# A change to a kernel

A Trainium2 kernel in raw Bass for eight cores. Each change is traced through the code before it is run; then its result is given, and at the end why.

## The inputs

From the reference program:

~~~python
D_MODEL = 1024
BATCH = 16
SEQ = 2048
DEPTH = 1
HEAD_DIM = 64
HEADS_PER_GROUP = 8
DILATED_GROUPS = ((128, 1), (512, 4), (2048, 16))
N_ATTN_HEADS = HEADS_PER_GROUP * len(DILATED_GROUPS)
ATTN_QKV_WIDTH = N_ATTN_HEADS * HEAD_DIM
ATTN_OUT_WIDTH = HEADS_PER_GROUP * HEAD_DIM
N_FOURIER_GROUPS = 4
FOURIER_GROUP_DIM = 128
FOURIER_WIDTH = N_FOURIER_GROUPS * FOURIER_GROUP_DIM
D_FF = 4 * D_MODEL
NUM_BUCKETS = 32
REL_MAX_DISTANCE = 1024
Q_OFF = 0
K_OFF = Q_OFF + ATTN_QKV_WIDTH
V_OFF = K_OFF + ATTN_QKV_WIDTH
F_OFF = V_OFF + ATTN_QKV_WIDTH
GA_OFF = F_OFF + FOURIER_WIDTH
GF_OFF = GA_OFF + D_MODEL
IN_WIDTH = GF_OFF + D_MODEL
DEEPNORM_ALPHA = (2 * DEPTH) ** 0.25
DEEPNORM_BETA = (8 * DEPTH) ** -0.25
LN_EPS = 1e-5
NEG_INF = -1e30
def setup_inputs(seed: int = 0) -> dict:
    key = jax.random.key(seed)
    ks = jax.random.split(key, 16)
    f32 = jnp.float32
    nrm = lambda k, shape, scale: jax.random.normal(k, shape, f32) * scale
    return {
        "x": nrm(ks[0], (BATCH, SEQ, D_MODEL), 1.0),
        "rel_bias": nrm(ks[1], (NUM_BUCKETS, N_ATTN_HEADS), 0.1),
        "w_in": nrm(ks[2], (DEPTH, D_MODEL, IN_WIDTH), D_MODEL ** -0.5),
        "w_fourier_out": nrm(ks[3], (DEPTH, FOURIER_WIDTH, D_MODEL), DEEPNORM_BETA * FOURIER_WIDTH ** -0.5),
        "w_attn_out": nrm(ks[4], (DEPTH, ATTN_OUT_WIDTH, D_MODEL), DEEPNORM_BETA * ATTN_OUT_WIDTH ** -0.5),
        "w_out": nrm(ks[5], (DEPTH, D_MODEL, D_MODEL), DEEPNORM_BETA * D_MODEL ** -0.5),
        "ln1_g": 1.0 + nrm(ks[6], (DEPTH, D_MODEL), 0.02),
        "ln1_b": nrm(ks[7], (DEPTH, D_MODEL), 0.02),
        "w_up": nrm(ks[8], (DEPTH, D_MODEL, D_FF), D_MODEL ** -0.5),
        "b_up": nrm(ks[9], (DEPTH, D_FF), 0.02),
        "w_down": nrm(ks[10], (DEPTH, D_FF, D_MODEL), DEEPNORM_BETA * D_FF ** -0.5),
        "b_down": nrm(ks[11], (DEPTH, D_MODEL), 0.02),
        "ln2_g": 1.0 + nrm(ks[12], (DEPTH, D_MODEL), 0.02),
        "ln2_b": nrm(ks[13], (DEPTH, D_MODEL), 0.02),
    }
~~~

## The kernel

This version passes the check below. Parts that the changes do not touch are left out, as marked.

~~~python
import numpy as np
import ml_dtypes
import concourse.bass as bass
import concourse.mybir as mybir
from concourse.bass_utils import run_bass_kernel_spmd
F32 = mybir.dt.float32
BF16 = mybir.dt.bfloat16
AF = mybir.ActivationFunctionType
ALU = mybir.AluOpType
NCORES = 8
S = 2048
D = 1024
# ... lines 13 to 29 left out
    __slots__ = ("eng", "fn", "deps", "dma", "sem", "val", "signal", "idx")
class KB:
# ... lines 32 to 42 left out
    def op(self, eng, fn, reads=(), writes=(), dma=False, is_out=False, after=()):
        o = Op()
        o.eng, o.fn, o.dma, o.signal, o.idx = eng, fn, dma, False, self.n
# ... lines 46 to 91 left out
    def emit(self):
# ... lines 93 to 126 left out
        with nc.Block() as block:
            @block.sync
            def _(eng):
                run("sp", eng)
            @block.scalar
            def _(eng):
                run("act", eng)
            @block.vector
            def _(eng):
                run("dve", eng)
            @block.gpsimd
            def _(eng):
                run("pool", eng)
            @block.tensor
            def _(eng):
                run("pe", eng)
class Mem:
# ... lines 144 to 146 left out
    def at(self, name, start, nbytes, nres=1):
# ... lines 148 to 167 left out
    def free(self, *names):
        for nm in names:
            hit = [reg for reg in self.regions if reg[4] == nm and reg[3]]
            assert len(hit) == 1, nm
            hit[0][3] = False
    def view(self, off, dtype, shape, parts=128, p0=0):
# ... lines 174 to 197 left out
def build(debug=None, nseq=NSEQ):
    nc = bass.Bass("TRN2", target_bir_lowering=False)
    kb = KB(nc)
    mem = Mem(nc)
# ... lines 202 to 215 left out
    dft_d = din("dft", [2, 2, 128, 8, 512], BF16)
    c1024_d = din("c1024", [1, S], BF16)
# ... lines 218 to 221 left out
    vecb_d = din("vecb", [128, 5, D])
# ... lines 223 to 228 left out
    bank_free = list(range(8))
    def next_bank():
        i = bank_free.pop(0)
        return banks[i], bres[i]
    def bfree(br):
        i = bres.index(br)
        assert i not in bank_free
        bank_free.append(i)
    cur = [0]
    def const(name, dtype, shape, nres=1):
# ... lines 239 to 247 left out
    alt, alt_r = const("alt", BF16, [2])
    wfc, wfc_r = const("wfc", BF16, [8, 516], nres=8)
# ... lines 250 to 254 left out
    def place(s, name, dtype, shape, off, parts=128, nres=1):
        n = 1
        for s_ in shape:
            n *= s_
        nb = n * (4 if dtype == F32 else 2)
        assert off + nb <= TOT, name
        a = BASE + (off if s % 2 == 0 else TOT - off - nb)
        return mem.view(a, dtype, shape, parts), mem.at(name, a, nb, nres)
    def dma(eng, out, in_, reads=(), writes=(), is_out=False, after=()):
        return kb.op(eng, lambda e: e.dma_start(out=out, in_=in_), reads, writes, dma=True, is_out=is_out, after=after)
# ... lines 265 to 271 left out
    def evac_copy(out, in_, reads, writes, scale=None, eng=None):
        if eng is None:
            eng = ("act", "dve")[evac_rr[0] % 2]
            evac_rr[0] += 1
        if eng == "act":
            if scale is None:
                return kb.op("act", lambda e: e.activation(out=out, in_=in_, func=AF.Copy), reads, writes)
            return kb.op("act", lambda e: e.activation(out=out, in_=in_, func=AF.Copy, scale=scale), reads, writes)
        if scale is None:
            return kb.op("dve", lambda e: e.tensor_copy(out=out, in_=in_), reads, writes)
        return kb.op("dve", lambda e: e.tensor_scalar(out=out, in0=in_, scalar1=scale, scalar2=None, op0=ALU.mult),
                     reads, writes)
    def mm(out, lhsT, rhs, start, stop, reads, writes, skip=False):
        if skip:
            return kb.op("pe", lambda e: e.matmul(out, lhsT, rhs, start=start, stop=stop, skip_group_check=True),
                         reads, writes)
        return kb.op("pe", lambda e: e.matmul(out, lhsT, rhs, start=start, stop=stop), reads, writes)
    class Ring:
        def __init__(self, n, nbuf, load):
            self.n, self.nbuf, self.load, self.nxt = n, nbuf, load, 0
        def need(self, k):
            lim = min(self.n - 1, k + self.nbuf - 1)
            while self.nxt <= lim:
                self.load(self.nxt, self.nxt % self.nbuf)
                self.nxt += 1
# ... lines 297 to 305 left out
    def emit_scratch_casts(n):
        for _ in range(n):
# ... lines 308 to 310 left out
    den_s = nc.dram_tensor("den_s", [1, 2 * S], F32).ap()
    rden_s = nc.dram_tensor("rden_s", [1, 2 * S], F32).ap()
    den_sr = [Res("den_s")]
    rden_sr = [Res("rden_s")]
    class _Stop(Exception):
        pass
# ... lines 317 to 323 stand in the diff
        q = Seq()
        q.xT, q.xT_r = place(s, "xT", BF16, [8, S], 0, nres=5)
        q.wv, q.wv_r = place(s, "wv", BF16, [2, 8, 512], 32768, nres=2)
        q.wqk, q.wqk_r = place(s, "wqk", BF16, [2, 2, 8, 128], 65536, nres=2)
        q.tab, q.tab_r = place(s, "tab", BF16, [3, 1024], 73728, nres=3)
# ... lines 329 to 335 stand in the diff
        q.wv_ring = Ring(3, 2, lambda k, b: dma("pool", q.wv[:, b], wv_d[k], after=q.gate, writes=[q.wv_r[b]]))
        q.tab_ring = Ring(12, 3, load_tab)
        q.jobs = [lambda: q.wv_ring.load(0, 0), lambda: load_x(0, 0, 256, [q.xT_r[0]]),
                  lambda: load_x(0, 256, 512, [q.xT_r[4]]), lambda: load_x(1, 0, 512, [q.xT_r[1]]),
                  lambda: q.wqk_ring.load(0, 0), lambda: load_x(2, 0, 512, [q.xT_r[2]]),
                  lambda: load_x(3, 0, 512, [q.xT_r[3]]), lambda: q.tab_ring.load(0, 0),
# ... lines 342 to 348 left out
    if True:
        def run_seq(s):
            q_ = nxt_q.pop(s)
            xT, xT_r = q_.xT, q_.xT_r
            wv, wv_r, wv_ring = q_.wv, q_.wv_r, q_.wv_ring
            wqk, wqk_r, wqk_ring = q_.wqk, q_.wqk_r, q_.wqk_ring
# ... lines 355 to 363 stand in the diff
            def wfc_steps():
                kb.op("dve", lambda e: e.memset(wfc[:, :, 260:516:64], 0.0), writes=wfc_r)
                for dc in range(8):
                    bk, br = next_bank()
                    for j in range(4):
                        mm(bk[:, j * 128:(j + 1) * 128], wft[:, j, dc * 128:(dc + 1) * 128],
                           ccsc[:, 0:128], j == 0, True, wft_r + ccsc_r, [br], skip=True)
                        if j == 3:
                            def ev(bk=bk, br=br, dc=dc):
                                v = bk[:, :].rearrange("p (j n) -> p j n", j=4)
                                evac_copy(wfc[:, dc, 0:256].rearrange("p (j n) -> p j n", j=4),
                                          v[:, :, 0:64], [br], [wfc_r[dc]], eng="act")
                                evac_copy(wfc[:, dc, 256:260].unsqueeze(2), v[:, :, 64:65], [br], [wfc_r[dc]],
                                          eng="act")
                                evac_copy(wfc[:, dc, 260:516].rearrange("p (j n) -> p j n", j=4)[:, :, 1:64],
                                          v[:, :, 65:128], [br], [wfc_r[dc]], eng="act")
                                bfree(br)
                            late.append(ev)
                        yield
            late = []
# ... lines 384 to 386 left out
            def v_chunk_steps(g, d, nkc, c, eng):
                seg, kc = c // nkc, c % nkc
                t0 = (128 * kc) * d + seg
                if len(bank_free) < 2:
                    run_late()
                bk, br = next_bank()
                for dc in range(8):
                    if d == 1:
                        lhsT = xT[:, dc, t0:t0 + 128]
                        xres = [xT_r[0 if t0 < 256 else 4]] if t0 < 512 else [xT_r[t0 // 512]]
                    elif d == 4:
                        lhsT = xT[:, dc, t0:t0 + 509:4]
                        xres = xr_of(kc)
                    else:
                        lhsT = xT[:, dc, seg:S:16]
                        xres = xT_r
# ... lines 403 to 410 stand in the diff
                        else:
                            late.append(ev)
                    yield
            qk, qk_r = place(s, "qk", BF16, [2, 2, S], 132864, nres=4)
            def proj_block(k, which, tq, eng):
                d = GROUPS[pairs[k][1]][1]
                wb = k % 2
                if len(bank_free) < 2:
                    run_late()
                bk, br = next_bank()
                for dc in range(8):
                    mm(bk[:, :], wqk[:, wb, which, dc, :], xT[:, dc, tq * 512:(tq + 1) * 512],
                       dc == 0, dc == 7, xr_of(tq) + [wqk_r[wb]], [br])
                    if dc == 7:
                        dst = qk[:, wb, which, :].rearrange("p (r l) -> p r l", r=d)[
                            :, :, tq * 512 // d:(tq + 1) * 512 // d]
                        src = bk[:, :].rearrange("p (m r) -> p r m", r=d)
                        def ev(dst=dst, src=src, bk=bk, br=br, which=which):
                            evac_copy(dst, src, [br], [qk_r[wb * 2 + which]],
                                      scale=(0.125 if which == 0 else None), eng=eng)
                            bfree(br)
                        if eng is None:
                            ev()
                        else:
                            late.append(ev)
                    yield
            def run_late():
# ... lines 438 to 444 stand in the diff
                        pass
                    run_late()
                for t2 in ((), (0, 1), (2,), (3,))[tq]:
                    for which in range(2):
                        for _ in proj_block(0, which, t2, None):
                            pass
            if s == 0:
# ... lines 452 to 458 stand in the diff
            acc0, acc0_r = place(s, "acc0", F32, [2, S], 149248, parts=65, nres=2)
# ... lines 460 to 472 stand in the diff
            def norm_dma(pp_):
                acc, acc_r = accs[pp_ % 2]
                dma("sp", den_s, acc[64:65, :, :].rearrange("o e t -> o (e t)"), reads=acc_r, writes=den_sr)
                dma("sp", rd, den_s.rearrange("o (p j) -> (o p) j", j=32), reads=den_sr, writes=rd_r)
            def norm_rec():
                kb.op("dve", lambda e: e.reciprocal(out=rd, in_=rd), rd_r, rd_r)
                dma("sp", rden_s.rearrange("o (p j) -> (o p) j", j=32), rd, reads=rd_r, writes=rden_sr)
                dma("sp", rbc.rearrange("p e t -> p (e t)"), rden_s.to_broadcast([64, 2 * S]), reads=rden_sr, writes=rbc_r)
# ... lines 481 to 493 stand in the diff
                wqk_ring.need(k)
                for which in range(2):
                    for tq in range(4):
                        for _ in proj_block(k, which, tq, eng):
                            yield
            def v_steps(g, eng=None):
                d = GROUPS[g][1]
                wv_ring.need(g)
                ones_col(g)
# ... lines 503 to 508 stand in the diff
                        yield
# ... lines 510 to 530 stand in the diff
                        kT = qk[b0:b0 + 64, wb, 1, :]
                        qkres = [qk_r[wb * 2], qk_r[wb * 2 + 1]]
                        visits = []
                        for c in range(16):
                            seg, kc = c // nkc, c % nkc
                            qa, qb = max(0, 128 * kc - 64), min(L, 128 * kc + 192)
# ... lines 537 to 541 left out
                            visits.append((c, seg * L + qa, qb - qa, j0, bank_i, bcol))
# ... lines 543 to 575 left out
                        for (c, q0, w, j0, bank_i, bcol) in visits:
                            pos = q0
                            while pos < q0 + w:
                                ot = pos // 512
                                end = min(q0 + w, (ot + 1) * 512)
                                pieces.append((bank_i, c, ot, pos, end, bcol + pos - q0))
                                total[ot] += 1
                                pos = end
                        queue = []
                        cur = [0, 0, None]
                        def emit_pv(bi, pb, pend):
                            for pc in pieces:
                                if pc[0] == bi:
                                    queue.append(pc + (pb,))
                            while cur[0] < 4:
                                ot = cur[0]
                                ready = [pc for pc in queue if pc[2] == ot]
                                if not ready:
                                    break
                                for pc in ready:
                                    queue.remove(pc)
                                    (b_, c, o_, pos, end, pcol, pb_) = pc
                                    if cur[2] is None:
                                        if not bank_free:
# ... lines 600 to 625 stand in the diff
                                pend.append(merge)
                                cur[0] += 1
                                cur[1], cur[2] = 0, None
                        return nb, emit_qk, emit_exp, emit_pv
                    heads = [make_head(0), make_head(1)]
                    items = [(hd, bi) for bi in range(heads[0][0]) for hd in heads]
                    def qk_pair(ii):
                        gens = [it[0][1](it[1]) for it in items[ii:ii + 2]]
# ... lines 634 to 636 left out
                                    gens.remove(gn)
                    qk_pair(0)
                    dense = dense_for(pair_i)
                    per = NDENSE[pair_i] // len(items)
# ... lines 641 to 648 stand in the diff
                        pb = pt_cnt[0] % 5
                        pt_cnt[0] += 1
                        it[0][2](it[1], pb)
                        for fn in late:
                            fn()
                        late.clear()
                        for mfn in pend:
                            mfn()
# ... lines 657 to 669 stand in the diff
                            next(dense, None)
                        if last is not None:
                            last[0][0][3](last[0][1], last[1], pend)
                        last = (it, pb)
                    for _ in dense:
                        pass
                    for fn in late:
                        fn()
                    late.clear()
                    last[0][0][3](last[0][1], last[1], pend)
                    for mfn in pend:
                        mfn()
                    if s == 0 and pair_i == 3:
# ... lines 683 to 770 stand in the diff
                    evac_copy(psb[:, sb_, :], pb[m][0][:, :], [pb[m][1]], [psb_r[sb_]], eng="act")
                    bfree(pb[m][1])
                for m in range(2):
                    sb_ = 2 * kt + m
# ... lines 775 to 802 stand in the diff
            wout, wout_r = place(s, "wout", BF16, [8, D], 151552)
            wup, wup_r = place(s, "wup", BF16, [2, 8, 512], 102400, nres=2)
            dma("sp", wout, wout_s, reads=wout_sr, writes=wout_r)
# ... lines 806 to 826 stand in the diff
            def ln_fin(sb):
                kb.op("dve", lambda e: e.bn_aggr(
                    out=st[:, sb, 12:14], in_=st[:, sb, 0:12].rearrange("p (a b) -> p a b", a=2)),
                    [st_r[sb]], [st_r[sb]])
                kb.op("dve", lambda e: e.tensor_scalar(
                    out=st[:, sb, 13:14], in0=st[:, sb, 13:14], scalar1=EPS, scalar2=None, op0=ALU.add),
# ... lines 833 to 836 left out
            def nbias(sb):
                kb.op("dve", lambda e: e.scalar_tensor_tensor(
                    out=st[:, sb, 15:16], in0=st[:, sb, 12:13], scalar=-1.0, in1=st[:, sb, 14:15],
                    op0=ALU.mult, op1=ALU.mult), [st_r[sb]], [st_r[sb]])
# ... lines 841 to 892 left out
            def ln2_norm(tq, sub, w):
# ... lines 894 to 907 left out
                kb.op("pool", lambda e: e.tensor_tensor(
                    out=R[:, w:1024], in0=R[:, w:1024], in1=vecb[:, VG2, w:1024], op=ALU.mult),
                    [Rr[0], vecb_r[VG2]], Rr)
                kb.op("pool", lambda e: e.tensor_tensor(
                    out=R[:, w:1024], in0=R[:, w:1024], in1=vecb[:, VB2, w:1024], op=ALU.add),
                    [Rr[0], vecb_r[VB2]], Rr)
                stores.append((lambda dst, srcap, rs: lambda: dma("sp", dst, srcap, reads=rs, is_out=True))(
                    out_d[s, tok, :], R[:, :], Rr))
            for dc in range(8):
                wg_ring.need(dc)
                emit_scratch_casts(1)
# ... lines 919 to 927 stand in the diff
                    for af in range(2):
                        bk, br = next_bank()
                        for kc in range(8):
                            mm(bk[:, :], wgt[:, af, kc, :], xT[:, kc, cs], kc == 0, kc == 7,
                               xr_of(tq) + [wgt_r[af]], [br])
                        kb.op("act", (lambda bk, gbuf, af: lambda e: e.activation(
                            out=gts[:, gbuf, af, :], in_=bk[:, :], func=AF.Sigmoid))(bk, gbuf, af),
                            [br], [gts_r[gbuf * 2 + af]])
                        bfree(br)
# ... lines 937 to 943 stand in the diff
                    bfree(bra)
# ... lines 945 to 951 stand in the diff
                    bfree(brf)
                    kb.op("dve", (lambda gbuf, dc, cs: lambda e: e.tensor_tensor(
                        out=mergedT[:, dc, cs], in0=t12[:, 0, :], in1=t12[:, 1, :], op=ALU.add))(gbuf, dc, cs),
                        [t12_r[0], t12_r[1]], [mergedT_r[dc if dc < 7 else 7 + tq]])
# ... lines 956 to 959 left out
            if debug is not None and debug[0] == "mergedT" and s == 0:
                finish_debug(mergedT, mergedT_r)
            mem.free("xT", "attnT", "reft", "wao", "wfo", "wgB", "gts", "t12")
# ... lines 963 to 970 stand in the diff
            wdx = []
            VC, VG2, VB2 = range(3)
            def load_vecb():
                for q in range(3):
                    dma("sp", vecb[:, q], vecb_d[:, 2 + q, :], writes=[vecb_r[q]])
                kb.op("dve", lambda e: e.scalar_tensor_tensor(
                    out=vecb[:, VC], in0=vb1, scalar=ALPHA, in1=vecb[:, VC], op0=ALU.mult, op1=ALU.add),
                    vb1_r + [vecb_r[VC]], [vecb_r[VC]])
            def up_fg(tq, fg):
                k = tq * 8 + fg
                wup_ring.need(k)
# ... lines 982 to 1118 left out
def host_inputs(x, rel_bias, w_in, w_fourier_out, w_attn_out, w_out, ln1_g, ln1_b, w_up, b_up, w_down, b_down,
# ... lines 1120 to 1122 left out
    Q, K_, V_, F_, GA, GF = 0, 1536, 3072, 4608, 5120, 6144
    def tile_w(w):
        return np.ascontiguousarray(w.reshape(8, 128, -1).transpose(1, 0, 2))
    wqk = np.stack([np.stack([tile_w(w_in[:, Q + 128 * p:Q + 128 * (p + 1)]),
# ... lines 1127 to 1140 left out
    wdn = np.ascontiguousarray(wd.reshape(4, 8, 128, 2, 512).transpose(3, 0, 2, 1, 4)).reshape(8, 128, 8, 512)
    rb = np.asarray(rel_bias, f32)
    i = np.arange(128)[:, None]
    j = np.arange(256)[None, :]
    rel = i - j + 64
# ... lines 1146 to 1152 stand in the diff
            t_ = np.where(valid, rb[bk, 8 * g + 2 * pp_ + e2], f32(NEG))
            if d == 16:
                tab[k, :, 128 * e2:128 * e2 + 128] = t_[:, 64:192]
            else:
                tab[k, :, 512 * e2:512 * e2 + 512] = np.tile(t_, (1, 2))
    n = np.arange(S, dtype=np.int64)
    ang = 2.0 * np.pi * ((n[:, None] * n[None, :]) % S).astype(np.float64) / S
    cs = np.stack([np.cos(ang), np.sin(ang)]) / np.sqrt(S)
    c1024 = np.ascontiguousarray(cs[0, S // 2:S // 2 + 1, :]).astype(ml_dtypes.bfloat16)
    dft = cs[:, :S // 2, :S // 2].reshape(2, 8, 128, 2, 512).transpose(3, 0, 2, 1, 4)
    alt = np.repeat(cs[0, :128, S // 2:S // 2 + 1], 2, axis=1).astype(ml_dtypes.bfloat16)
    dft = np.ascontiguousarray(dft).astype(ml_dtypes.bfloat16)
# ... lines 1165 to 1169 left out
    def pp(v):
# ... lines 1171 to 1199 left out
~~~

## The check

Each version is built for the chip and then run in the instruction-level simulator with its race detector on. The run must end, and the outputs must be finite and agree with the reference within bounds. A version can fail by a data race, a semaphore race, a deadlock, NaN or inf, wrong values, a read of memory that it has not written, or a refusal by the build. The simulator fills memory that was never written with NaN and refuses most reads of bytes that still belong to an earlier tile.

## Change 1, to the kernel above

~~~diff
--- before.py
+++ after.py
@@ -317,7 +317,8 @@
     def finish_debug(ap, rs):
         dma("sp", dbg_d, ap, reads=rs, is_out=True)
         raise _Stop()
-    pair_order = [4 * g + pp for pp in range(4) for g in range(3)]
+    pairs = [(pp, g) for pp in range(4) for g in ((0, 1, 2) if pp < 3 else (2, 1, 0))]
+    pair_order = [4 * g + pp for pp, g in pairs]
     class Seq:
         pass
     def prefetch(s):
@@ -329,7 +330,7 @@
         def load_x(tq, h0, h1, res):
             dma("pool", q.xT[:, :, tq * 512 + h0:tq * 512 + h1], xt_d[s, tq][:, :, h0:h1], after=q.gate, writes=res)
         def load_tab(k, b):
-            n = 256 if k % 3 == 2 else 1024
+            n = 256 if pairs[k][1] == 2 else 1024
             dma("pool", q.tab[:, b, 0:n], tab_d[k][:, 0:n], after=q.gate, writes=[q.tab_r[b]])
         q.wqk_ring = Ring(12, 2, lambda k, b: dma("pool", q.wqk[:, b], wqk_d[pair_order[k]].rearrange(
             "a p c n -> p a c n"), after=q.gate, writes=[q.wqk_r[b]]))
@@ -355,9 +356,9 @@
             tab, tab_r, tab_ring = q_.tab, q_.tab_r, q_.tab_ring
             def xr_of(tq):
                 return [xT_r[0], xT_r[4]] if tq == 0 else [xT_r[tq]]
-            V, V_r = place(s, "V", BF16, [3, 16, 8, 65], 82944, nres=3)
-            def ones_col(g, V=V, V_r=V_r):
-                kb.op("dve", lambda e: e.memset(V[:, g, :, :, 64:65], 1.0), writes=[V_r[g]])
+            Vs = [place(s, "V%d" % g, BF16, [16, 8, 65], 82944 + 16640 * g) for g in range(3)]
+            def ones_col(g):
+                kb.op("dve", lambda e: e.memset(Vs[g][0][:, :, :, 64:65], 1.0), writes=Vs[g][1])
             ones_col(0)
             if s == 0:
                 wft, wft_r = place(s, "wft", BF16, [4, D], 49152)
@@ -403,8 +404,8 @@
                     mm(bk[:, :], lhsT, wv[:, g % 2, dc, :], dc == 0, dc == 7, xres + [wv_r[g % 2]], [br])
                     if dc == 7:
                         def ev(bk=bk, br=br):
-                            evac_copy(V[:, g, c, :, 0:64], bk[:, :].rearrange("p (h e) -> p h e", h=8), [br],
-                                      [V_r[g]], eng=eng)
+                            evac_copy(Vs[g][0][:, c, :, 0:64], bk[:, :].rearrange("p (h e) -> p h e", h=8), [br],
+                                      Vs[g][1], eng=eng)
                             bfree(br)
                         if eng is None:
                             ev()
@@ -438,7 +439,6 @@
                 for fn in late:
                     fn()
                 late.clear()
-            pairs = [(pp, g) for pp in range(4) for g in range(3)]
             for tq in range(4):
                 for c in range(4 * tq, 4 * tq + 4):
                     for _ in v_chunk_steps(0, 1, 16, c, "act" if (s > 0 and tq < 3) else None):
@@ -452,7 +452,7 @@
                 dma("pool", wft, wft_d, writes=wft_r)
             tab_ring.need(0)
             def tab_exp(k):
-                n = 256 if k % 3 == 2 else 1024
+                n = 256 if pairs[k][1] == 2 else 1024
                 kb.op("act", lambda e: e.activation(out=tab[:, k % 3, 0:n], in_=tab[:, k % 3, 0:n], func=AF.Exp),
                       [tab_r[k % 3]], [tab_r[k % 3]])
             tab_exp(0)
@@ -460,13 +460,13 @@
             acc1_r = []
             acc1 = None
             PTa, PTa_r = place(s, "PT", BF16, [3, 512], 79872, nres=3)
-            PTb, PTb_r = place(s, "PT2", BF16, [2, 512], 198528, nres=2)
+            PTb, PTb_r = place(s, "PT2", BF16, [2, 512], 198656, nres=2)
             PTs = [PTa[:, 0], PTa[:, 1], PTa[:, 2], PTb[:, 0], PTb[:, 1]]
             PT_r = PTa_r + PTb_r
             rbc, rbc_r = place(s, "rbc", F32, [2, S], 165632, parts=64)
             rd, rd_r = place(s, "rd", F32, [32], 182016)
             if s > 0:
-                attn_t = place(s, "attnT", BF16, [4, S], 49152, nres=4)
+                attn_t = place(s, "attnT", BF16, [4, S], 49152, nres=7)
             else:
                 attn_t = None
             accs = [(acc0, acc0_r), None]
@@ -481,13 +481,12 @@
             def norm_mul(pp_, part=None):
                 acc, acc_r = accs[pp_ % 2]
                 attnT, attnT_r = attn_t
-                for e2 in range(2):
-                    for tq in ((0, 1), (2, 3))[part % 2] if part is not None and part // 2 == e2 else (
-                            range(4) if part is None else ()):
+                for tq in range(4) if part is None else (part,):
+                    for e2 in range(2):
                         cs = slice(tq * 512, (tq + 1) * 512)
                         kb.op("dve", (lambda cs, e2: lambda e: e.tensor_tensor(
                             out=attnT[64 * e2:64 * e2 + 64, pp_, cs], in0=acc[0:64, e2, cs], in1=rbc[:, e2, cs],
-                            op=ALU.mult))(cs, e2), [acc_r[e2]] + rbc_r, [attnT_r[pp_]])
+                            op=ALU.mult))(cs, e2), [acc_r[e2]] + rbc_r, [attnT_r[pp_ if pp_ < 3 else 3 + tq]])
             pt_cnt = [0]
             pending_norm = None
             def proj_steps(k, eng=None):
@@ -503,6 +502,46 @@
                 for c in range(16):
                     for _ in v_chunk_steps(g, d, S // d // 128, c, eng):
                         yield
+            H = S // 2
+            def fold(c):
+                b = c % 2
+                lo = 1 if c == 0 else 0
+                x0 = xT[:, :, 128 * c + lo:128 * c + 128]
+                x1 = xT[:, :, S - 128 * c - lo:S - 128 * c - 128:-1]
+                for eo, op in ((0, ALU.add), (1, ALU.subtract)):
+                    kb.op("dve", (lambda b, lo, x0, x1, eo, op: lambda e: e.tensor_tensor(
+                        out=xeo[:, b, eo, :, lo:128], in0=x0, in1=x1, op=op))(b, lo, x0, x1, eo, op),
+                        xT_r, [xeo_r[b]])
+                if c == 0:
+                    kb.op("dve", lambda e: e.tensor_copy(out=xeo[:, 0, 0, :, 0:1], in_=xT[:, :, 0:1]), xT_r, [xeo_r[0]])
+                    kb.op("dve", lambda e: e.memset(xeo[:, 0, 1, :, 0:1], 0.0), (), [xeo_r[0]])
+            def ab_steps():
+                for c in range(8):
+                    for eo, n0, n1 in ((0, 0, 260), (1, 260, 516)):
+                        if len(bank_free) < 2:
+                            run_late()
+                        bk, br = next_bank()
+                        for dc in range(8):
+                            mm(bk[:, 0:n1 - n0], xeo[:, c % 2, eo, dc, :], wfc[:, dc, n0:n1], dc == 0, dc == 7,
+                               [xeo_r[c % 2], wfc_r[dc]], [br])
+                            if dc == 7:
+                                def ev(bk=bk, br=br, c=c, eo=eo, n0=n0, n1=n1):
+                                    evac_copy(AB[:, c, n0:n1], bk[:, 0:n1 - n0], [br], [AB_r[2 * c + eo]], eng="act")
+                                    bfree(br)
+                                    if eo == 1 and c + 2 < 8:
+                                        fold(c + 2)
+                                late.append(ev)
+                            yield
+                bk, br = next_bank()
+                a1024, a1024_r = fx["a1024"]
+                for dc in range(8):
+                    mm(bk[0:1, 0:260], xT[:, dc, H:H + 1], wfc[:, dc, 0:260], dc == 0, dc == 7, xT_r + [wfc_r[dc]], [br])
+                    if dc == 7:
+                        def ev2(bk=bk, br=br):
+                            evac_copy(a1024, bk[0:1, 0:260], [br], a1024_r, eng="act")
+                            bfree(br)
+                        late.append(ev2)
+                    yield
             def dense_for(k):
                 if k < 2:
                     for _ in v_steps(k + 1, "act"):
@@ -510,21 +549,25 @@
                 if k + 1 < len(pairs):
                     for _ in proj_steps(k + 1, "act"):
                         yield
+                if k == 11:
+                    for _ in ab_steps():
+                        yield
                 if s == 0 and k in (2, 3):
                     for _ in range(16):
                         next(wfc_gen, None)
                         yield
             wfc_gen = wfc_steps() if s == 0 else iter(())
-            dftb, dftb_r = place(s, "dftb", BF16, [2, 8, 512], 182144, nres=2)
-            dft_ring = Ring(4, 2, lambda k, b: dma("sp", dftb[:, b], dft_d[k // 2, k % 2], writes=[dftb_r[b]]))
-            NDENSE = [192, 192] + [80 if s == 0 else 64] * 2 + [64] * 7 + [0]
+            fx = {}
+            NDENSE = [192, 192] + [80 if s == 0 else 64] * 2 + [64] * 7 + [144]
+            AB, AB_r = place(s, "AB", BF16, [8, 516], 182144, nres=16)
+            xeo, xeo_r = place(s, "xeo", BF16, [2, 2, 8, 128], 190400, nres=2)
             for pair_i, (pp, g) in enumerate(pairs):
                 if True:
                     win, d = GROUPS[g]
                     L = S // d
                     nkc = L // 128
                     wb = pair_i % 2
-                    def make_head(e2, g=g, d=d, L=L, nkc=nkc, pp=pp, wb=wb, ts=pair_i % 3):
+                    def make_head(e2, g=g, d=d, L=L, nkc=nkc, pp=pp, wb=wb, ts=pair_i % 3, fresh=pair_i % 3 == 0):
                         hg = 2 * pp + e2
                         b0 = 64 * e2
                         qT = qk[b0:b0 + 64, wb, 0, :]
@@ -600,26 +643,26 @@
                                             run_late()
                                         cur[2] = next_bank()
                                     ob, obr = cur[2]
-                                    mm(ob[0:65, pos - ot * 512:end - ot * 512], V[:, g, c, hg, :],
+                                    mm(ob[0:65, pos - ot * 512:end - ot * 512], Vs[g][0][:, c, hg, :],
                                        PTs[pb_][:, pcol:pcol + end - pos],
-                                       cur[1] == 0, False, [V_r[g], PT_r[pb_]], [obr], skip=True)
+                                       cur[1] == 0, False, Vs[g][1] + [PT_r[pb_]], [obr], skip=True)
                                     cur[1] += 1
                                 if cur[1] < total[ot]:
                                     break
                                 ob, obr = cur[2]
                                 def merge(ot=ot, ob=ob, obr=obr):
                                     acc, acc_r = accs[pp % 2]
+                                    src = ob[0:65, :]
                                     if g == 0:
                                         av = acc[:, e2, ot * 512:(ot + 1) * 512]
-                                        kb.op("dve", lambda e: e.tensor_copy(out=av, in_=ob[0:65, :]),
-                                              [obr], [acc_r[e2]])
                                     elif g == 1:
                                         av = acc[:, e2, ot:S:4]
-                                        kb.op("dve", lambda e: e.tensor_tensor(out=av, in0=ob[0:65, :], in1=av, op=ALU.add),
-                                              [obr, acc_r[e2]], [acc_r[e2]])
                                     else:
                                         av = acc[:, e2, :].rearrange("p (n r) -> p r n", r=16)[:, 4 * ot:4 * ot + 4, :]
-                                        src = ob[0:65, :].rearrange("p (j n) -> p j n", j=4)
+                                        src = src.rearrange("p (j n) -> p j n", j=4)
+                                    if fresh:
+                                        kb.op("dve", lambda e: e.tensor_copy(out=av, in_=src), [obr], [acc_r[e2]])
+                                    else:
                                         kb.op("dve", lambda e: e.tensor_tensor(out=av, in0=src, in1=av, op=ALU.add),
                                               [obr, acc_r[e2]], [acc_r[e2]])
                                     bfree(obr)
@@ -641,8 +684,20 @@
                     if pair_i >= 1:
                         emit_scratch_casts(1)
                     tab_ring.need(pair_i)
+                    if pair_i == 10:
+                        mem.free("V2")
+                        fx["dft0"] = place(s, "dft0", BF16, [2, 8, 512], 116224, nres=2)
                     if pair_i == 11:
-                        dft_ring.need(0)
+                        mem.free("V1", "acc0")
+                        fx["dft1"] = place(s, "dft1", BF16, [2, 8, 512], 99584, nres=2)
+                        c1024, c1024_r = place(s, "c1024", BF16, [S], 149248, parts=1)
+                        a1024, a1024_r = place(s, "a1024", BF16, [260], 153344, parts=1)
+                        fx["a1024"] = (a1024, a1024_r)
+                        dma("sp", c1024, c1024_d, writes=c1024_r)
+                    if pair_i >= 10:
+                        tb, tb_r = fx["dft%d" % (pair_i - 10)]
+                        for k in range(2):
+                            dma("sp", tb[:, k], dft_d[pair_i - 10, k], writes=[tb_r[k]])
                     pend = []
                     last = None
                     for ii, it in enumerate(items):
@@ -657,13 +712,14 @@
                         pend = []
                         if ii == 4 and pair_i + 1 < len(pairs):
                             tab_exp(pair_i + 1)
-                        if pending_norm is not None and g == 1:
-                            if ii == 1:
-                                norm_rec()
-                            if 9 <= ii < 13:
-                                norm_mul(pending_norm, ii - 9)
-                            if ii == 12:
+                        if pending_norm is not None and pair_i % 3 == 0 and ii == len(items) - 2:
+                            norm_rec()
+                        if pending_norm is not None and pair_i % 3 == 1 and ii >= len(items) - 4:
+                            norm_mul(pending_norm, ii - len(items) + 4)
+                            if ii == len(items) - 1:
                                 pending_norm = None
+                        if pair_i == 10 and ii in (8, 10):
+                            fold((ii - 8) // 2)
                         if ii % 2 == 0 and ii + 2 < len(items):
                             qk_pair(ii + 2)
                         for _ in range(per):
@@ -683,88 +739,64 @@
                         for _ in wfc_gen:
                             pass
                         mem.free("wft")
-                        attn_t = place(s, "attnT", BF16, [4, S], 49152, nres=4)
+                        attn_t = place(s, "attnT", BF16, [4, S], 49152, nres=7)
                     if pair_i == 2:
                         mem.free("wv")
                         accs[1] = place(s, "acc1", F32, [2, S], 32768, parts=65, nres=2)
-                if g == 2:
+                if pair_i % 3 == 2:
                     norm_dma(pp)
                     pending_norm = pp
-            mem.free("wqk", "tab", "PT", "PT2", "V", "qk", "acc0")
+            mem.free("wqk", "tab", "PT", "PT2", "V0", "qk")
             attnT, attnT_r = attn_t
             wao, wao_r = place(s, "wao", BF16, [4, D], 65536)
             wfo, wfo_r = place(s, "wfo", BF16, [4, D], 73728)
             dma("pool", wao, wao_d, writes=wao_r)
             dma("pool", wfo, wfo_d, writes=wfo_r)
-            H = S // 2
-            xeo, xeo_r = place(s, "xeo", BF16, [3, 2, 8, 128], 149248, nres=3)
-            AB, AB_r = place(s, "AB", BF16, [8, 516], 102400, nres=16)
-            c1024, c1024_r = place(s, "c1024", BF16, [S], 110656, parts=1)
-            a1024, a1024_r = place(s, "a1024", BF16, [260], 114752, parts=1)
             psb, psb_r = place(s, "psb", F32, [4, 512], 132864, nres=4)
-            nyq, nyq_r = place(s, "nyq", BF16, [S], 141056, parts=4)
-            dma("sp", c1024, c1024_d, writes=c1024_r)
-            def fold(c):
-                b = c % 3
-                lo = 1 if c == 0 else 0
-                x0 = xT[:, :, 128 * c + lo:128 * c + 128]
-                x1 = xT[:, :, S - 128 * c - lo:S - 128 * c - 128:-1]
-                for eo, op in ((0, ALU.add), (1, ALU.subtract)):
-                    kb.op("dve", (lambda b, lo, x0, x1, eo, op: lambda e: e.tensor_tensor(
-                        out=xeo[:, b, eo, :, lo:128], in0=x0, in1=x1, op=op))(b, lo, x0, x1, eo, op),
-                        xT_r, [xeo_r[b]])
-                if c == 0:
-                    kb.op("dve", lambda e: e.tensor_copy(out=xeo[:, 0, 0, :, 0:1], in_=xT[:, :, 0:1]), xT_r, [xeo_r[0]])
-                    kb.op("dve", lambda e: e.memset(xeo[:, 0, 1, :, 0:1], 0.0), (), [xeo_r[0]])
-            fold(0)
-            fold(1)
-            bk, br = next_bank()
-            for dc in range(8):
-                mm(bk[0:1, 0:260], xT[:, dc, H:H + 1], wfc[:, dc, 0:260], dc == 0, dc == 7, xT_r + [wfc_r[dc]], [br])
-            evac_copy(a1024, bk[0:1, 0:260], [br], a1024_r, eng="act")
-            bfree(br)
-            for c in range(8):
-                if c + 2 < 8:
-                    fold(c + 2)
-                for eo, n0, n1 in ((0, 0, 260), (1, 260, 516)):
-                    bk, br = next_bank()
-                    for dc in range(8):
-                        mm(bk[:, 0:n1 - n0], xeo[:, c % 3, eo, dc, :], wfc[:, dc, n0:n1], dc == 0, dc == 7,
-                           [xeo_r[c % 3], wfc_r[dc]], [br])
-                    evac_copy(AB[:, c, n0:n1], bk[:, 0:n1 - n0], [br], [AB_r[2 * c + eo]], eng="act")
-                    bfree(br)
-            norm_rec()
+            nyq, nyq_r = place(s, "nyq", BF16, [S], 141056, parts=4, nres=2)
+            reft, reft_r = place(s, "reft", BF16, [4, S], 81920, nres=8)
             AEr = AB_r[0::2]
             AOr = AB_r[1::2]
             msl = ((0, 128), (128, 256), (256, 260))
             for kt in range(2):
                 k0 = kt * 512
                 pb = [next_bank() for _ in range(3)]
-                dft_ring.need(2 * kt)
+                dftb, dftb_r = fx["dft%d" % kt]
                 for c in range(8):
                     for m in range(3):
                         a, z = msl[m]
                         mm(pb[m][0][0:z - a, :], AB[:, c, a:z], dftb[:, 0, c, :], c == 0, False,
-                           AEr + [dftb_r[0]], [pb[m][1]])
+                           [AEr[c], dftb_r[0]], [pb[m][1]])
                 for m in range(3):
                     a, z = msl[m]
                     mm(pb[m][0][0:z - a, :], a1024[0:1, a:z], c1024[0:1, k0:k0 + 512], False, True,
                        a1024_r + c1024_r, [pb[m][1]])
                 if kt == 0:
-                    norm_mul(pending_norm)
-                    mem.free("acc1", "rbc", "rd")
-                    reft, reft_r = place(s, "reft", BF16, [4, S], 32768, nres=4)
+                    bkh, brh = next_bank()
+                    for c in range(9):
+                        for m in range(3):
+                            a, z = msl[m]
+                            if c < 8:
+                                mm(bkh[0:z - a, m:m + 1], AB[:, c, a:z], alt[:, 0:1], c == 0 and m == 0, False,
+                                   [AEr[c]] + alt_r, [brh], skip=True)
+                            else:
+                                mm(bkh[0:z - a, m:m + 1], a1024[0:1, a:z], c1024[0:1, H:H + 1], False, True,
+                                   a1024_r + c1024_r, [brh], skip=True)
+                    evac_copy(nyq[:, H:H + 1], bkh[0:4, 2:3], [brh], [nyq_r[1]], eng="act")
+                    for ch in range(4):
+                        evac_copy(reft[:, ch, H:H + 1], bkh[:, ch % 2:ch % 2 + 1], [brh], [reft_r[2 * ch + 1]], eng="act")
+                    bfree(brh)
+                    norm_rec()
                 qb = [next_bank() for _ in range(2)]
-                dft_ring.need(2 * kt + 1)
                 for c in range(8):
                     for m in range(2):
                         mm(qb[m][0][:, :], AB[:, c, 260 + 128 * m:388 + 128 * m], dftb[:, 1, c, :], c == 0, c == 7,
-                           AOr + [dftb_r[1]], [qb[m][1]])
+                           [AOr[c], dftb_r[1]], [qb[m][1]])
                 bk, br = pb[2]
                 lo = 1 if kt == 0 else 0
                 mir = slice(S - k0 - lo, S - k0 - 512, -1)
-                evac_copy(nyq[:, k0:k0 + 512], bk[0:4, :], [br], nyq_r, eng="act")
-                evac_copy(nyq[:, mir], bk[0:4, lo:512], [br], nyq_r, eng="act")
+                evac_copy(nyq[:, k0:k0 + 512], bk[0:4, :], [br], [nyq_r[kt]], eng="act")
+                evac_copy(nyq[:, mir], bk[0:4, lo:512], [br], [nyq_r[kt]], eng="act")
                 bfree(br)
                 for m in range(2):
                     sb_ = 2 * kt + m
@@ -775,28 +807,19 @@
                     for (ch, sgn, sgm) in ((m, ALU.add, ALU.subtract), (2 + m, ALU.subtract, ALU.add)):
                         kb.op("dve", (lambda ch, sgn, sb_, m, k0, qb: lambda e: e.tensor_tensor(
                             out=reft[:, ch, k0:k0 + 512], in0=psb[:, sb_, :], in1=qb[m][0][:, :], op=sgn))(
-                            ch, sgn, sb_, m, k0, qb), [psb_r[sb_], qb[m][1]], [reft_r[ch]])
+                            ch, sgn, sb_, m, k0, qb), [psb_r[sb_], qb[m][1]], [reft_r[2 * ch + kt]])
                         kb.op("dve", (lambda ch, sgm, sb_, m, mir, lo, qb: lambda e: e.tensor_tensor(
                             out=reft[:, ch, mir], in0=psb[:, sb_, lo:512], in1=qb[m][0][:, lo:512], op=sgm))(
-                            ch, sgm, sb_, m, mir, lo, qb), [psb_r[sb_], qb[m][1]], [reft_r[ch]])
+                            ch, sgm, sb_, m, mir, lo, qb), [psb_r[sb_], qb[m][1]], [reft_r[2 * ch + kt]])
                     bfree(qb[m][1])
-            bk, br = next_bank()
-            for c in range(9):
-                for m in range(3):
-                    a, z = msl[m]
-                    if c < 8:
-                        mm(bk[0:z - a, m:m + 1], AB[:, c, a:z], alt[:, 0:1], c == 0 and m == 0, False,
-                           AEr + alt_r, [br], skip=True)
-                    else:
-                        mm(bk[0:z - a, m:m + 1], a1024[0:1, a:z], c1024[0:1, H:H + 1], False, True,
-                           a1024_r + c1024_r, [br], skip=True)
-            evac_copy(nyq[:, H:H + 1], bk[0:4, 2:3], [br], nyq_r, eng="act")
-            for ch in range(4):
-                evac_copy(reft[:, ch, H:H + 1], bk[:, ch % 2:ch % 2 + 1], [br], [reft_r[ch]], eng="act")
-            bfree(br)
-            for m in range(2):
-                dma("sp", reft[0:128:64, 2 + m, :], nyq[2 * m:2 * m + 2, :], reads=nyq_r, writes=[reft_r[2 + m]])
-            mem.free("xeo", "AB", "c1024", "a1024", "psb", "nyq", "dftb")
+                for m in range(2):
+                    for cs in ((slice(0, 512), slice(S - 511, S)) if kt == 0 else (slice(512, S - 511),)):
+                        dma("sp", reft[0:128:64, 2 + m, cs], nyq[2 * m:2 * m + 2, cs], reads=[nyq_r[kt]],
+                            writes=[reft_r[4 + 2 * m + kt]])
+                if kt == 0:
+                    norm_mul(pending_norm)
+                    mem.free("acc1", "rbc", "rd")
+            mem.free("xeo", "AB", "c1024", "a1024", "psb", "nyq", "dft0", "dft1")
             if debug is not None and debug[0] == "reft" and s == 0:
                 finish_debug(reft, reft_r)
             mergedT, mergedT_r = place(s, "mergedT", BF16, [8, S], 167936, nres=11)
@@ -806,21 +829,24 @@
             wup_ring = Ring(32, 2, lambda k, b: dma("sp", wup[:, b], wup_s[k % 8], reads=[wup_sr[k % 8]],
                                                     writes=[wup_r[b]]))
             wup_ring.need(0)
-            wgs = [place(s, "wgA", BF16, [2, 8, 128], 81920, nres=2), place(s, "wgB", BF16, [2, 8, 128], 86016, nres=2)]
-            gts, gts_r = place(s, "gts", BF16, [2, 2, 512], 90112, nres=4)
-            t12, t12_r = place(s, "t12", F32, [2, 512], 94208, nres=2)
+            wgs = [place(s, "wgA", BF16, [2, 8, 128], 145152, nres=2), place(s, "wgB", BF16, [2, 8, 128], 36864, nres=2)]
+            gts, gts_r = place(s, "gts", BF16, [2, 2, 512], 40960, nres=4)
+            t12, t12_r = place(s, "t12", F32, [2, 512], 45056, nres=2)
             vb1, vb1_r = place(s, "vb1", F32, [D], 98304)
             wg_ring = Ring(8, 2, lambda k, b: dma(
                 "pool", wgs[b][0], wg_d.rearrange("(a c) p k n -> c p a k n", a=2)[k], writes=wgs[b][1]))
             xr, xr_r = place(s, "xr", F32, [2, D], 126976, nres=2)
             hb, hb_r = place(s, "hb", BF16, [4, D], 118784, nres=4)
-            Rs = [place(s, "R0", F32, [4, D], 135168, nres=4)]
+            Rs = []
+            vg1, vg1_r = place(s, "vg1", F32, [D], 32768)
             def Rt(tq, sub):
                 a_, r_ = Rs[tq % 2]
                 return a_[:, sub, :], [r_[sub]]
             xr_ring = Ring(16, 2, lambda k, b: dma("sp", xr[:, b, :], x_d[s, k * 128:(k + 1) * 128, :],
                                                    writes=[xr_r[b]]))
             stores = []
+            xr_ring.need(0)
+            dma("sp", vg1, vecb_d[:, 0, :], writes=vg1_r)
             dma("sp", vb1, vecb_d[:, 1, :], writes=vb1_r)
             def ln_half(src, sb, half, rs):
                 kb.op("dve", lambda e: e.bn_stats(out=st[:, sb, half * 6:half * 6 + 6], in_=src), rs, [st_r[sb]])
@@ -919,9 +945,7 @@
                 wgt, wgt_r = wgs[dc % 2]
                 if dc == 7:
                     mem.free("wgA")
-                    vg1, vg1_r = place(s, "vg1", F32, [D], 81920)
-                    xr_ring.need(0)
-                    dma("sp", vg1, vecb_d[:, 0, :], writes=vg1_r)
+                    Rs.append(place(s, "R0", F32, [4, D], 135168, nres=4))
                 for tq in range(4):
                     cs = slice(tq * 512, (tq + 1) * 512)
                     gbuf = (dc * 4 + tq) % 2
@@ -937,7 +961,7 @@
                     bka, bra = next_bank()
                     for hp in range(4):
                         mm(bka[:, :], wao[:, hp, dc * 128:(dc + 1) * 128], attnT[:, hp, cs], hp == 0, hp == 3,
-                           attnT_r + wao_r, [bra])
+                           attnT_r[0:3] + [attnT_r[3 + tq]] + wao_r, [bra])
                     kb.op("dve", (lambda bka, gbuf: lambda e: e.tensor_tensor(
                         out=t12[:, 0, :], in0=bka[:, :], in1=gts[:, gbuf, 0, :], op=ALU.mult))(bka, gbuf),
                         [bra, gts_r[gbuf * 2]], [t12_r[0]])
@@ -945,7 +969,7 @@
                     bkf, brf = next_bank()
                     for gq in range(4):
                         mm(bkf[:, :], wfo[:, gq, dc * 128:(dc + 1) * 128], reft[:, gq, cs], gq == 0, gq == 3,
-                           reft_r + wfo_r, [brf])
+                           reft_r[0::2] * (tq in (0, 3)) + reft_r[1::2] * (tq > 0) + wfo_r, [brf])
                     kb.op("dve", (lambda bkf, gbuf: lambda e: e.tensor_tensor(
                         out=t12[:, 1, :], in0=bkf[:, :], in1=gts[:, gbuf, 1, :], op=ALU.mult))(bkf, gbuf),
                         [brf, gts_r[gbuf * 2 + 1]], [t12_r[1]])
@@ -963,8 +987,8 @@
             Rs.append(place(s, "R1", F32, [4, D], 16384, nres=4))
             h1T, h1T_r = place(s, "h1T", BF16, [8, 512], 90112)
             rr, rr_r = place(s, "rr", F32, [2, 512], 86016, nres=2)
-            wdn, wdn_r = place(s, "wdn", BF16, [2, 8, 512], 65536, nres=2)
-            hidT, hidT_r = place(s, "hidT", BF16, [32, 512], 32768, nres=32)
+            wdn, wdn_r = place(s, "wdn", BF16, [2, 8, 512], 69632, nres=2)
+            hidT, hidT_r = place(s, "hidT", BF16, [32, 512], 36864, nres=32)
             vecb, vecb_r = place(s, "vecb", F32, [3, D], 4096, nres=3)
             wdn_ring = Ring(32 if s + 1 < nseq else 28, 2, lambda k, b: dma(
                 "sp", wdn[:, b], wdn_s[k % 8], reads=[wdn_sr[k % 8]], writes=[wdn_r[b]]))
@@ -1146,7 +1170,8 @@
     valid = np.abs(rel) <= 64
     tab = np.zeros((12, 128, 1024), f32)
     for k in range(12):
-        pp_, g = k // 3, k % 3
+        pp_ = k // 3
+        g = k % 3 if pp_ < 3 else 2 - k % 3
         d = GROUPS[g][1]
         bk = t5_buckets(rel * d)
         for e2 in range(2):
~~~

### Trace

1. Hunks in order.
- `pairs`: pp=3 runs groups (2,1,0); `pair_order`, `load_tab`, `tab_exp` and host `tab` follow.
- `V` becomes `V0`/`V1`/`V2` at 82944, 99584, 116224, each 16640 B.
- `PT2` moves to 198656; `attnT` nres=7; `norm_mul` loops by `tq`.
- `fold` and `ab_steps` move into the attention loop; `AB` at 182144, `xeo` (2 buffers) at 190400; `dft_ring` removed; `NDENSE[11]`=144.
- `merge` copies when `fresh`, otherwise adds.
- Pair 10: frees `V2`, places `dft0`. Pair 11: frees `V1`, `acc0`, places `dft1`, `c1024`, `a1024`.
- `norm_rec`, `norm_mul`, `norm_dma` keyed on `pair_i % 3`.
- `reft` at 81920, nres=8; `nyq` nres=2; bank `bkh` inside kt=0; split `nyq` DMAs.
- `wgA`, `wgB`, `gts`, `t12`, `vg1`, `R0`, `wdn`, `hidT` move; matmul read lists narrow.

2. Pair order. Host k=9,10,11 gives g=2-k%3=2,1,0, equal to `pairs[9..11]`; `pair_order` gives 11,7,3. The table slot stays `k % 3`, matching `ts`. Widths: `load_tab` and `tab_exp` both use 256 at k=9 and 1024 at k=11. Consistent.

3. `fresh`. Pair 9 (g=2) copies first into `acc1`: `av` is "p r n"[4ot:4ot+4], so ot=0..3 covers residues 0..15, all 2048 tokens. Pairs 10 and 11 add onto written data. Shapes of `src` and `av` are [65,4,128] both. One PSUM input per DVE op.

4. Attention-phase space. `AB` 8·516·2=8256: 182144..190400. `xeo` 2·2·8·128·2=8192: 190400..198592. `PT2` 198656..200704; `mergedT` already ends at 167936+32768=200704, so `TOT` allows it. `dft0` 116224..132608, below `qk` 132864; `V2` last read in pair 9. `dft1` 99584..115968; `V1` last read in pair 10. `c1024` 149248..153344, `a1024` to 153864, inside `acc0`. `Mem.at` and `KB.op` bodies are left out; the code uses free-then-place throughout as its ordering mechanism.

5. Is `acc0` read after its free? Its last user is pp=2: `norm_dma(2)` after pair 8, `norm_rec` in pair 9, `norm_mul` parts 0..3 at the last four `ii` of pair 10. `pending_norm` becomes None at the last `ii`. The free at pair 11 comes after. For pp=0: parts land in pair 4; `acc0` is rewritten by pp=2 in pair 6. For s=0 `attn_t` is placed after pair 3, before pair 4. Lines 537-575 fix `len(items)` and are left out; four or more items suffice. pp=3: `norm_rec` at kt=0, then `norm_mul(pending_norm)`, then the free of `acc1`, `rbc`, `rd`.

6. `xeo` double buffer. `fold(0)` at ii=8 and `fold(1)` at ii=10 of pair 10; the old code tested `ii == 12` for g=1, and pair 10 is g=1, so these trips exist. `fold(c+2)` is emitted from the eo=1 `ev` of chunk c, after both matmul groups of chunk c are traced, so the write-after-read on `xeo_r[c%2]` is recorded. Is it traced before chunk c+2 reads the buffer? The `ev` sits in `late`, and chunk c+1's 16 steps lie between. `late` flushes once per `ii`, and each `ii` runs `per`=144//len(items) steps. With at least 13 items, as for g=1, per ≤ 11; with 16, per=9. For the flush to be missed, 17 steps must pass without one, needing per ≥ 17, so 8 items or fewer. Pair 11 is g=0: its table slot holds 512 columns per head like g=1, and its visits total 14·256+2·192=3968 columns, about 8 banks of 512 per head, 16 items. per=9 closes it.

7. Does the tail `for _ in dense: pass` run unflushed? `ab_steps` yields 8·2·8+8=136 times; 16·9=144 ≥136, so the loop consumes all. With any count from 9 to 18 items other than small remainders, per·items stays ≥136 (17·8=136, 18·8=144). `ev2` is flushed by the `late` loop. `wfc` is finished after pair 3 for s=0.

8. PSUM banks in pair 11. `ab_steps` uses the same `len(bank_free) < 2` guard as `proj_block`, one bank per 8 steps, the same rate as `v_chunk_steps` in pair 0 (g=0, per=12). The a1024 `next_bank()` has no guard. With per=9, step 121 (c=7, eo=1 start) is in ii=13 (steps 118..126), step 128 and step 129 are in ii=14 (127..135). So the eo=1 bank is still in `late` at step 129. At ii=14 the test `ii + 2 < len(items)` is false, so no `qk_pair` takes banks; at most the ii=15 score bank, two output banks, pending merges and one dense bank are held, leaving free banks among 8.

9. Fourier stage banks. kt=0: `pb` 3, `bkh` 1 freed, `qb` 2. `bkh`: only c=0,m=0 has start; m=0 writes 128 partitions, so bits clear on all four quadrants, and columns 1 and 2 overwrite first. The Trainium skill, "PSUM — Partial Sum Buffer", states this idiom holds for disjoint columns. It is a bank separate from `pb`, whose groups are closed. All readers of `bkh` are on act.

10. `reft` resources. kt=0 writes 0..511 and `mir` = slice(2047,1536,-1) = 1537..2047 under `reft_r[2ch]`. kt=1 writes 512..1023 and slice(1536,1024,-1) = 1025..1536 under `reft_r[2ch+1]`; column 1024 also goes under `2ch+1`. DMAs: S-511=1537, so slices 0..511, 1537..2047 and 512..1536 match; ch=2+m gives index 4+2m+kt. `nyq[:, H]` is under `nyq_r[1]`, read by the kt=1 DMA. Readers: tq=0 even only; tq=1 (512..1023) odd; tq=2 (1024..1535) odd; tq=3 (1536..2047) both. Every column's writer is listed. `attnT`: pp<3 uses 0..2, pp=3 uses 3+tq, as read.

11. Placement of `reft` 81920..98304: overlaps `PT` (to 82944) and `V0`, both freed before it; `wfo` ends at 81920. `psb` and `nyq` (132864..145152) lie in freed `qk`.

12. Gate phase. `wup` 102400..118784, `hb` 118784..126976, `xr` 126976..135168 lie over freed `dft0`, `dft1`, `psb`. `vb1` 98304..102400 adjoins `reft`. `wgA` 145152..149248; `wout` starts at 151552 over freed `c1024`/`a1024`. `vg1` 32768..36864, `wgB` ..40960, `gts` ..45056, `t12` ..49152, all in freed `acc1`, ending at `attnT`. `R0` 135168..151552 covers `wgA` and is placed after its free at dc=7; `wgA` is last read at dc=6, and `wg_ring.need(7)` loads nothing new. `Rs` order stays R0, R1.

13. FFN phase. `hidT` 36864..69632, `wdn` 69632..86016, `rr` 86016..90112, `h1T` 90112..98304: disjoint, all over names freed at "xT", "attnT", "reft", and clear of `vg1`. Is `vg1` at 32768 a clash with the next sequence's prefetch? `place` mirrors odd s: `wv` at mirrored 200704-49152=151552..167936 and `xT` over `mergedT`, unchanged by this diff. `wqk` mirrors to 126976..135168 and `tab` to 120832..126976, over `xr` and `hb`, also unmoved. The extra `wdn` buffer `wdx` and the frees in lines 982-1118 are left out.

14. Weighing. No certain fault appears in the printed lines. The riskiest new access is the deferred `fold(c + 2)` write into `xeo[:, c % 2]`, closed by `for fn in late: fn()` each `ii` with per=9 below the 17-step gap. Next are the narrowed `reft_r` lists, closed by the tq=3 union, and the unguarded `next_bank()`. The version is expected to pass.

Verdict before the run: it passes the check (chance of passing: 77 in 100).

### Result

The version failed with a data race.

~~~text
RaceCondition: Single-core race (core 0)
WRITE(pool) without proper synchronization with prior op WRITE(pool) that updates d_10 to 32, but this WRITE only waited on d_10 >= 16. The prior op is SDMA packets on HWDGE queue of SP (qSPDynamicHW) engines 0,1 (#26 on engine 0).
The two writes touch different bytes of one aligned 4-byte SBUF block, which the hardware read-modify-writes as a unit.
Prior Instruction I-271 :  SP DMACopy out=[dt.bfloat16@pool_set+51537:[[6807552, 2], [1, 511]]] in=[dt.bfloat16@pool_set+77009:[[106368, 2], [1, 511]]] queue=qSPDynamicHW mode=Copy oob_is_err=True cce_op=AluOpType.bypass single_packet=False ant_dge_precooked=False  update:S[d_10]+=16
Current Instruction I-9031 : DVE TensorTensor out=[dt.bfloat16@pool_set+51536:[[106368, 128], [-1, 512]]] in=[dt.float32@pool_set+36712:[[53184, 128], [1, 512]], dt.float32@bank4_set:[[512, 128], [1, 512]]] op=AluOpType.add  update:S[s_dve]++1
~~~

## Trying a fix

The prior line, I-271, is the kt=0 `nyq` DMA on SP: it writes 511 elements from +51537 and takes d_10 to 32. The current line, I-9031, is the DVE kt=1 mirrored subtraction-and-add family: 512 elements down from +51536, and it waited only for d_10 >= 16. These are `reft` columns 1537..2047 and 1536..1025 of channel 2. Columns 1536 and 1537 share one aligned 4-byte block. The change's split into `reft_r[2 * ch + kt]` puts them under different resources, so nothing orders DVE after the DMA. Step 10 counted columns, not blocks. The kt=1 mirrored write must wait for the last kt=0 writer; reading `reft_r[2 * ch]` supplies that and leaves the tq=0 read list narrow. The kt=1 DMA then follows through `reft_r[2 * ch + 1]`. The boundaries at 512 and 1024 are even.

~~~diff
--- before.py
+++ after.py
@@ -811,5 +811,5 @@
                         kb.op("dve", (lambda ch, sgm, sb_, m, mir, lo, qb: lambda e: e.tensor_tensor(
                             out=reft[:, ch, mir], in0=psb[:, sb_, lo:512], in1=qb[m][0][:, lo:512], op=sgm))(
-                            ch, sgm, sb_, m, mir, lo, qb), [psb_r[sb_], qb[m][1]], [reft_r[2 * ch + kt]])
+                            ch, sgm, sb_, m, mir, lo, qb), [psb_r[sb_], qb[m][1], reft_r[2 * ch]], [reft_r[2 * ch + kt]])
                     bfree(qb[m][1])
                 for m in range(2):
~~~

The added read makes the kt=1 mirrored write wait for the second kt=0 DMA, which is the last writer of `reft_r[2 * ch]`; the kt=1 DMA waits for that DVE write. The edge points backwards in program order, so it adds no cycle, and no space moves. The `nyq` boundary at 1536 is written by ACT alone. What remains is a fault hidden later, in the gate or FFN placements or in left-out lines. Chance of passing: 82 in 100.

The patched version passed the check.

The run confirms that the order supplied by reading `reft_r[2 * ch]` removes the race, and no second fault shows; the patched version was not run on a chip. The patch cures the fault and keeps the split resources. It gives up the overlap of the kt=1 mirrored writes of channels 2 and 3 with the kt=0 `nyq` DMAs. For channels 0 and 1 the read names only an earlier DVE write. The waits that read and write lists make are built in lines of `KB` that are left out; that the added read yields this wait rests on the try's reading of them and on the passing run.

## Why change 1 failed

The deciding rule comes from the message: an aligned 4-byte SBUF block is read-modify-written as a unit, so a DMA write and a DVE write of different bytes in it need an order. Before the change, one resource per channel, `reft_r[ch]`, and one whole-row DMA issued after all DVE writes protected these lines.

Harm on a chip is unsettled (not run). The Trainium skill, "SBUF — State Buffer", reports that bf16 DMAs 2 bytes past a 4-byte boundary write exactly the intended bytes.

The trace in hindsight. Step 10 reached the place and stopped short. Its count is right: "S-511=1537, so slices 0..511, 1537..2047 and 512..1536 match". But it treated the matter as settled there, as if disjoint columns under different resources needed no ordering, and then checked only the readers ("Every column's writer is listed"). It never paired the kt=0 DMA with the kt=1 DVE writes, although the offsets and the BF16 rows of `reft` are printed.

Step 14 is false where it says "No certain fault appears in the printed lines". It repeated the omission by closing the narrowed lists with "the tq=3 union", which orders reads only. In step 7, the range 9 to 18 is loose: 15 items gives 9·15=135, below 136, though two heads keep the count even. The rest of the trace did not decide the result.

To carry over. When one dependency resource over a bf16 SBUF buffer is split by column range, convert each boundary to bytes. Where it falls inside an aligned 4-byte word and an engine writes one side and a DMA the other, check that a shared resource or a wait orders them.
